# A change to a kernel

A Trainium2 kernel in Tile. Each change is traced through the code before it is run; then its result is given, and at the end why.

## The inputs

From the reference program:

~~~python
D_MODEL = 2048
BATCH = 1
SEQ = 256
DEPTH = 1
RET_HEADS = 8
RET_HEAD_DIM = 256
D_RET = RET_HEADS * RET_HEAD_DIM
CONV_GROUPS = 8
D_CONV = D_MODEL
CONV_WIDTH = 3
D_FF = 5632
CHUNK = 128
ROPE_BASE = 10000.0
EPS = 1e-6
N_BRANCHES = 2
IN_COLS = 4 * D_RET + 3 * D_CONV + N_BRANCHES * D_MODEL
kernel_name = "hybrid_retention_shortconv_convffn_adaln"
_drawn_inputs = setup_inputs
def setup_inputs(seed: int = 0) -> dict:
    key = jax.random.key(seed)
    ks = jax.random.split(key, 20)
    f32 = jnp.float32
    def nrm(k, shape, fan_in):
        return jax.random.normal(k, shape, f32) * (fan_in ** -0.5)
    x = jax.random.normal(ks[0], (BATCH, SEQ, D_MODEL), f32)
    c = jax.random.normal(ks[1], (BATCH, D_MODEL), f32)
    positions = jnp.broadcast_to(jnp.arange(SEQ, dtype=jnp.int32)[None, :], (BATCH, SEQ))
    return {
        "x": x,
        "c": c,
        "positions": positions,
        "norm1_g": 1.0 + 0.02 * jax.random.normal(ks[2], (DEPTH, D_MODEL), f32),
        "norm2_g": 1.0 + 0.02 * jax.random.normal(ks[3], (DEPTH, D_MODEL), f32),
        "w_ada": nrm(ks[4], (DEPTH, D_MODEL, 6 * D_MODEL), D_MODEL),
        "b_ada": 0.02 * jax.random.normal(ks[5], (DEPTH, 6 * D_MODEL), f32),
        "w_in": nrm(ks[6], (DEPTH, D_MODEL, IN_COLS), D_MODEL),
        "b_gate": 0.02 * jax.random.normal(ks[7], (DEPTH, N_BRANCHES * D_MODEL), f32),
        "w_sc": nrm(ks[8], (DEPTH, CONV_WIDTH, D_CONV), CONV_WIDTH),
        "w_ret_o": nrm(ks[9], (DEPTH, D_RET, D_MODEL), D_RET),
        "w_conv_o": nrm(ks[10], (DEPTH, D_CONV, D_MODEL), D_CONV),
        "w_mix_o": nrm(ks[11], (DEPTH, D_MODEL, D_MODEL), D_MODEL),
        "w_up": nrm(ks[12], (DEPTH, D_MODEL, D_FF), D_MODEL),
        "w_gate": nrm(ks[13], (DEPTH, D_MODEL, D_FF), D_MODEL),
        "w_ffconv": nrm(ks[14], (DEPTH, CONV_WIDTH, D_FF), CONV_WIDTH),
        "b_ffconv": 0.02 * jax.random.normal(ks[15], (DEPTH, D_FF), f32),
        "w_down": nrm(ks[16], (DEPTH, D_FF, D_MODEL), D_FF),
        "final_g": 1.0 + 0.02 * jax.random.normal(ks[17], (D_MODEL,), f32),
    }
def setup_inputs(seed=0):
    import zlib
    import numpy as np
    out = dict(_drawn_inputs(seed))
    spreads = {}
    factors = {'norm2_g': 4.788, 'b_gate': 8.0, 'b_ffconv': 8.0, 'final_g': 2.821}
    for name, (base, spread) in spreads.items():
        noise = np.random.default_rng([zlib.crc32(name.encode()), seed]).standard_normal(out[name].shape)
        drawn = base * np.exp(spread * noise) if base else spread * noise
        out[name] = __import__('jax').numpy.asarray(drawn.astype(out[name].dtype))
    for name, factor in factors.items():
        out[name] = (out[name] * factor).astype(out[name].dtype)
    return out
~~~

## The kernel

This version passes the check below.

~~~python
from contextlib import ExitStack
import numpy as np
import concourse.bass as bass
import concourse.tile as tile
from concourse import mybir
from concourse.masks import make_identity
from concourse._compat import with_exitstack
F32 = mybir.dt.float32
F32R = mybir.dt.float32r
I32 = mybir.dt.int32
BF16 = mybir.dt.bfloat16
AF = mybir.ActivationFunctionType
ALU = mybir.AluOpType
P = 128
S = 256
D = 2048
DFF = 5632
H = 8
KT = D // P
CB = 512
UK = 2
EPS = 1e-6
ROPE_BASE = 10000.0
INV_2PI_96 = 0xA2F9836E4E441529FC2757D1 >> 2
LOAD_AHEAD = 9
PREP_AHEAD = 2
IN_PSUM = (0,)
EARLY = "qk"
WHOLE = (1,)
ADA_QK, ADA_RET, ADA_CONV = 16, 21, 36
@with_exitstack
def tile_trunk_block(
    ctx: ExitStack,
    tc: tile.TileContext,
    x, c, positions, norm1_g, norm2_g, w_ada, b_ada, w_in, b_gate, w_sc,
    w_ret_o, w_conv_o, w_mix_o, w_up, w_gate, w_ffconv, b_ffconv, w_down,
    final_g, inv_freq, decay, out,
):
    nc = tc.nc
    x, positions, out = x[0], positions, out[0]
    w_ada, b_ada, w_in, b_gate, w_sc = w_ada[0], b_ada, w_in[0], b_gate[0], w_sc[0]
    w_ret_o, w_conv_o, w_mix_o = w_ret_o[0], w_conv_o[0], w_mix_o[0]
    w_up, w_gate, w_down = w_up[0], w_gate[0], w_down[0]
    w_ffconv, b_ffconv = w_ffconv[0], b_ffconv[0]
    const = ctx.enter_context(tc.tile_pool(name="const", bufs=1))
    big = ctx.enter_context(tc.tile_pool(name="big", bufs=14))
    wpool = ctx.enter_context(tc.tile_pool(name="wpool", bufs=3))
    work = ctx.enter_context(tc.tile_pool(name="work", bufs=5))
    small = ctx.enter_context(tc.tile_pool(name="small", bufs=3))
    ps_acc = ctx.enter_context(tc.tile_pool(name="ps_acc", bufs=6, space=bass.MemoryType.PSUM))
    ps_misc = ctx.enter_context(tc.tile_pool(name="ps_misc", bufs=2, space=bass.MemoryType.PSUM))
    serial = [0]
    def nm(s):
        serial[0] += 1
        return f"{s}_{serial[0]}"
    def acc_bank():
        return ps_acc.tile([P, 512], F32, tag="acc", name=nm("acc"))
    def misc_bank():
        return ps_misc.tile([P, 512], F32, tag="misc", name=nm("misc"))
    def blk8(name, shape, dtype):
        return big.tile(shape, dtype, tag="b8", name=nm(name))
    def w4(name, shape):
        return work.tile(shape, F32, tag="w4", name=nm(name))
    def act_blocks(name, n):
        return [blk8(name, [P, 4, 2, S], F32R) for _ in range(n)]
    def split(src, dst):
        nc.scalar.copy(dst[:, :, 0, :], src)
        nc.vector.tensor_tensor(
            dst[:, :, 1, :], src, dst[:, :, 0, :].bitcast(F32), op=ALU.subtract
        )
    ident = const.tile([P, P], F32, name="ident")
    make_identity(nc, ident)
    ones = const.tile([P, P], F32, name="ones")
    nc.gpsimd.memset(ones, 1.0)
    mhalf = const.tile([P, 8], F32, name="mhalf")
    nc.gpsimd.memset(mhalf, -0.5)
    warm = const.tile([P, 1], F32, name="warm")
    nc.vector.memset(warm, 0.0)
    nc.scalar.activation(warm, warm, AF.Sigmoid)
    x_tok = blk8("x_tok0", [P, D], F32), blk8("x_tok1", [P, D], F32)
    vec0 = w4("vec0", [P, P])
    nc.sync.dma_start(vec0[0:16, :], c[0].rearrange("(r k) -> r k", k=P))
    pos_i = small.tile([P, S], I32, tag="sb", name="pos_i")
    nc.sync.dma_start(pos_i, positions.to_broadcast([P, S]))
    ivf = const.tile([P, 1], F32, name="ivf")
    nc.sync.dma_start(ivf, inv_freq)
    for t in range(2):
        nc.sync.dma_start(x_tok[t], x[t * P:(t + 1) * P, :])
    def turned(vec, n, dst):
        pt = misc_bank()
        nc.tensor.transpose(pt[:, :n], vec[:n, :], ident[:n, :n])
        nc.vector.tensor_copy(dst, pt[:, :n])
        return dst
    c_raw = turned(vec0, 16, const.tile([P, KT], F32, name="c_raw"))
    c_act = const.tile([P, KT], F32, name="c_act")
    nc.scalar.activation(c_act, c_raw, AF.Sigmoid)
    nc.vector.tensor_mul(c_act, c_act, c_raw)
    cos_t = const.tile([P, S], F32, name="cos_t")
    sin_t = const.tile([P, S], F32, name="sin_t")
    def rotary_tables():
        magic = 1.5 * 2.0 ** 23
        parts = [float((INV_2PI_96 >> (84 - 12 * j)) & 0xFFF) * 2.0 ** (-12 * j - 12) for j in range(5)]
        v = nc.vector
        room = blk8("rotary", [P, 8, S], F32)
        ang, a_lo, turn, prod, near = (room[:, i, :] for i in range(5))
        v.tensor_copy(ang, pos_i)
        v.tensor_scalar_mul(ang, ang, ivf[:, 0:1])
        a_hi = small.tile([P, S], F32R, tag="ahi", bufs=1, name="a_hi")
        v.tensor_copy(a_hi, ang)
        v.tensor_sub(a_lo, ang, a_hi.bitcast(F32))
        def fraction(t):
            v.tensor_scalar(near, t, magic, magic, op0=ALU.add, op1=ALU.subtract)
            v.tensor_sub(t, t, near)
        first = True
        for a, whole, n in ((a_hi.bitcast(F32), 3, 5), (a_lo, 2, 4)):
            for j in range(n):
                if j < whole:
                    t = turn if first else prod
                    v.tensor_scalar_mul(t, a, parts[j])
                    fraction(t)
                    if not first:
                        v.tensor_add(turn, turn, prod)
                    first = False
                else:
                    v.scalar_tensor_tensor(turn, a, parts[j], turn, op0=ALU.mult, op1=ALU.add)
        fraction(turn)
        two_pi = 6.283185
        nc.scalar.activation(sin_t, turn, AF.Sin, scale=two_pi)
        v.tensor_scalar_add(turn, turn, 0.25)
        fraction(turn)
        nc.scalar.activation(cos_t, turn, AF.Sin, scale=two_pi)
    rotary_tables()
    def columns(rows, name):
        vec = w4(name, [P, P])
        r0 = 0
        for src in rows:
            v = src.rearrange("(r k) -> r k", k=P)
            nc.gpsimd.dma_start(vec[r0:r0 + v.shape[0], :], v)
            r0 += v.shape[0]
        dst = const.tile([P, r0], F32, name=name + "_t")
        return vec, r0, dst
    NF = DFF // P
    vec1 = columns([norm1_g[0], b_ada[0, 0:2 * D], norm2_g[0], b_ada[0, 3 * D:5 * D]], "vec1")
    vec2 = columns([b_gate, w_sc[0], w_sc[1], w_sc[2]], "vec2")
    vt1, vt2 = turned(*vec1), turned(*vec2)
    vt3 = turned(*columns([w_ffconv[0], w_ffconv[1]], "vec3"))
    vt4 = turned(*columns([w_ffconv[2], b_ffconv], "vec4"))
    n1, bias_sh1, bias_sc1 = vt1[:, 0:16], vt1[:, 16:32], vt1[:, 32:48]
    n2, bias_sh2, bias_sc2 = vt1[:, 48:64], vt1[:, 64:80], vt1[:, 80:96]
    bgate, wsc = vt2[:, 0:32], vt2[:, 32:80]
    wff0, wff1, wff2, bff = vt3[:, 0:NF], vt3[:, NF:2 * NF], vt4[:, 0:NF], vt4[:, NF:2 * NF]
    def rstd_of(parts, n, width, name):
        r = small.tile([P, 8], F32, tag="rstd", name=nm(name))
        nc.vector.tensor_scalar(r[:, :n], parts, 1.0 / width, EPS, op0=ALU.mult, op1=ALU.add)
        nc.gpsimd.tensor_tensor(r[:, :n], r[:, :n], mhalf[:, :n], op=ALU.pow)
        return r
    def sumsq(src, acc_col):
        junk = small.tile([P, 512], BF16, tag="junk", bufs=1, name=nm("junk"))
        n = src.shape[-1]
        nc.scalar.activation(junk[:, :n], src, AF.Square, accum_out=acc_col)
    ss_x = const.tile([P, 2, 4], F32, name="ss_x")
    diag = [w4("diag", [P, P]) for _ in range(2)]
    for t in range(2):
        for q in range(4):
            sumsq(x_tok[t][:, q * 512:(q + 1) * 512], ss_x[:, t, q:q + 1])
        ss_t = small.tile([P, 1], F32, tag="ss2", name=nm("ss_x2"))
        nc.vector.tensor_reduce(ss_t, ss_x[:, t], axis=mybir.AxisListType.X, op=ALU.add)
        r_x = rstd_of(ss_t, 1, D, "r_x")
        nc.vector.tensor_scalar_mul(diag[t], ident, r_x[:, 0:1])
    x_t = [blk8("x_t", [P, 8, S], F32) for _ in range(2)]
    for g in range(8):
        pt = misc_bank()
        for t in range(2):
            for k in range(2):
                kt = 2 * g + k
                nc.tensor.matmul(
                    pt[:, k * S + t * P:k * S + (t + 1) * P],
                    lhsT=x_tok[t][:, kt * P:(kt + 1) * P], rhs=diag[t], start=True, stop=True,
                )
        nc.scalar.copy(x_t[g // 4][:, 2 * (g % 4):2 * (g % 4) + 2, :].rearrange("p k s -> p (k s)"), pt)
    a1 = const.tile([P, KT], F32, name="a1")
    b1 = const.tile([P, KT], F32, name="b1")
    a2 = const.tile([P, KT], F32, name="a2")
    b2 = const.tile([P, KT], F32, name="b2")
    xn1 = act_blocks("xn1", 4)
    units = []
    later = []
    now = [0]
    def after(n, fn):
        later.append([now[0] + n, fn])
    class Call:
        def __init__(self, run=None, load=None):
            self.fn = {"run": run, "load": load}
        def load(self):
            if self.fn["load"]:
                self.fn["load"]()
        def prep(self):
            pass
        def run(self):
            if self.fn["run"]:
                self.fn["run"]()
    class Weights:
        def __init__(self, w, r0, c0, run, whole=False):
            self.w, self.r0, self.c0, self.run_, self.whole = w, r0, c0, run, whole
        def load(self):
            self.raw = wpool.tile([P, UK, CB], F32, tag="raw", bufs=6, name=nm("raw"))
            src = self.w[self.r0:self.r0 + UK * P, self.c0:self.c0 + CB]
            nc.sync.dma_start(self.raw, src.rearrange("(k p) n -> p k n", p=P))
        def prep(self):
            if self.whole:
                return
            self.hi = wpool.tile([P, UK, CB], F32R, tag="hi", name=nm("hi"))
            self.lo = wpool.tile([P, UK, CB], F32R, tag="lo", name=nm("lo"))
            nc.scalar.copy(self.hi, self.raw)
            nc.vector.tensor_tensor(self.lo, self.raw, self.hi.bitcast(F32), op=ALU.subtract)
        def run(self):
            self.run_(self)
    class Ada:
        def __init__(self, k0, nk, c0, c1, width, state, done, bias=False):
            self.k0, self.nk, self.c0, self.c1, self.width = k0, nk, c0, c1, width
            self.state, self.done, self.bias = state, done, bias
        def load(self):
            st, w = self.state, self.width
            if self.k0 == 0:
                st["acc"] = work.tile([P, 2, w], F32, tag="ada", bufs=2, name=nm("ada"))
                if self.bias:
                    nc.gpsimd.memset(st["acc"], 0.0)
                    nc.gpsimd.dma_start(st["acc"][0:1, :, :], self.cols(b_ada))
            self.raw = wpool.tile([P, self.nk, 2, w], F32, tag="raw", bufs=6, name=nm("raw"))
            for k in range(self.nk):
                r0 = (self.k0 + k) * P
                nc.sync.dma_start(self.raw[:, k], self.cols(w_ada[r0:r0 + P, :]))
        def cols(self, w):
            step = self.c1 - self.c0
            v = w[:, self.c0:self.c0 + 2 * step].rearrange("p (s n) -> p s n", s=2)
            return v[:, :, 0:self.width]
        def prep(self):
            acc = self.state["acc"]
            for k in range(self.nk):
                kt = self.k0 + k
                if kt == 0 and not self.bias:
                    nc.vector.tensor_scalar_mul(acc, self.raw[:, k], c_act[:, 0:1])
                    continue
                nc.vector.scalar_tensor_tensor(
                    acc, self.raw[:, k], c_act[:, kt:kt + 1], acc, op0=ALU.mult, op1=ALU.add
                )
            if self.k0 + self.nk == KT:
                self.done(acc)
        def run(self):
            pass
    def columns_of(acc, s0, n):
        ps = misc_bank()
        flat = acc.rearrange("p s n -> p (s n)")
        for i in range(n):
            nc.tensor.matmul(
                ps[:, i:i + 1], lhsT=flat[:, (s0 + i) * P:(s0 + i + 1) * P], rhs=ones[:, 0:1],
                start=True, stop=True,
            )
        return ps
    def shift_of(ps, b, bias, k0, n):
        nc.vector.tensor_tensor(b[:, k0:k0 + n], ps, bias[:, k0:k0 + n], op=ALU.add)
    def scale_of(ps, a, bias, norm, k0, n):
        sl = slice(k0, k0 + n)
        nc.vector.tensor_tensor(a[:, sl], ps, bias[:, sl], op=ALU.add)
        nc.vector.scalar_tensor_tensor(
            a[:, sl], a[:, sl], 1.0, norm[:, sl], op0=ALU.add, op1=ALU.mult)
    def products(ps, u, xt, k0, t, first, end):
        for k in range(UK):
            xk = xt(k0 + k)
            xh = xk[:, 0, t * P:(t + 1) * P]
            xl = xk[:, 1, t * P:(t + 1) * P]
            nc.tensor.matmul(ps, lhsT=xh, rhs=u.hi[:, k, :], start=k0 + k == first, stop=False)
            nc.tensor.matmul(ps, lhsT=xh, rhs=u.lo[:, k, :], start=False, stop=False)
            nc.tensor.matmul(ps, lhsT=xl, rhs=u.hi[:, k, :], start=False, stop=k0 + k == end - 1)
    def x_block(w, r0, c0, xt, nk, epilogue):
        st = {}
        def run_at(k0):
            def run(u):
                if k0 == 0:
                    st["ps"] = [acc_bank() for _ in range(2)]
                for t in range(2):
                    products(st["ps"][t], u, xt, k0, t, 0, nk)
                    if k0 + UK == nk:
                        epilogue(t, st["ps"][t])
            return run
        return [Weights(w, r0 + k0 * P, c0, run_at(k0)) for k0 in range(0, nk, UK)]
    def w_block(w, c0, xt, epilogue):
        st = {}
        def run_at(k0):
            def run(u):
                if k0 == 0:
                    st["ps"] = [acc_bank() for _ in range(4)]
                for i in range(4):
                    ps = st["ps"][i]
                    for k in range(UK):
                        xk = xt(k0 + k)
                        first, last = k0 + k == 0, k0 + k == KT - 1
                        nc.tensor.matmul(
                            ps, lhsT=u.hi[:, k, i * P:(i + 1) * P],
                            rhs=xk.rearrange("p h s -> p (h s)"), start=first, stop=False,
                        )
                        nc.tensor.matmul(
                            ps[:, 0:S], lhsT=u.lo[:, k, i * P:(i + 1) * P],
                            rhs=xk[:, 0, :], start=False, stop=last,
                        )
                    if last:
                        b = small.tile([P, S], F32, tag="sb", name=nm("sb"))
                        nc.scalar.copy(b, ps[:, S:2 * S])
                        epilogue(i, ps[:, 0:S], b)
            return run
        return [Weights(w, k0 * P, c0, run_at(k0)) for k0 in range(0, KT, UK)]
    def at(blocks):
        return lambda kt: blocks[kt // 4][:, kt % 4]
    xn1_at = at(xn1)
    chunks = [(0, 2), (2, 6), (6, 10), (10, 14), (14, 16)]
    def xn1_ready(k0, k1):
        def done(acc):
            n = k1 - k0
            ps = columns_of(acc, 0, 2 * n)
            shift_of(ps[:, 0:n], b1, bias_sh1, k0, n)
            scale_of(ps[:, n:2 * n], a1, bias_sc1, n1, k0, n)
            for k in range(k0, k1, 2):
                xk = x_t[k // 8][:, k % 8:k % 8 + 2, :]
                for i in range(2):
                    kt = k + i
                    nc.scalar.activation(
                        xk[:, i, :], xk[:, i, :], AF.Identity,
                        scale=a1[:, kt:kt + 1], bias=b1[:, kt:kt + 1],
                    )
                split(xk, xn1[k // 4][:, k % 4:k % 4 + 2])
        return done
    v_tok = [blk8("v_tok", [P, D], F32) for _ in range(2)]
    sg_tok = [blk8("sg_tok", [P, D], F32) for _ in range(2)]
    def in_block(col, e):
        return w_block(w_in, col, xn1_at, e)
    def whole_products(ps, u, k0, t, first, end):
        for k in range(k0, k0 + UK):
            nc.tensor.matmul(
                ps, lhsT=x_t[k // 8][:, k % 8, t * P:(t + 1) * P], rhs=u.raw[:, k - k0, :],
                start=k == first, stop=k == end - 1,
            )
    def start_block(j, in_psum, whole):
        dst = [(v_tok, sg_tok)[j // 4][t][:, (j % 4) * CB:(j % 4 + 1) * CB] for t in range(2)]
        st = {}
        def finish(t, ps, n):
            d = dst[t]
            if n == 0 and not in_psum:
                nc.scalar.copy(d, ps)
                return
            if not in_psum:
                nc.vector.tensor_tensor(d, ps, d, op=ALU.add)
            if n < len(chunks) - 1:
                return
            if j < 4:
                if in_psum:
                    nc.scalar.copy(d, ps)
            elif in_psum:
                nc.scalar.activation(d, ps, AF.Sigmoid)
                nc.vector.tensor_tensor(d, d, ps, op=ALU.mult)
            else:
                sig = work.tile([P, CB], F32, tag="xtmp", bufs=2, name=nm("sig"))
                nc.scalar.activation(sig, d, AF.Sigmoid)
                nc.vector.tensor_tensor(d, d, sig, op=ALU.mult)
        def run_at(n, k0):
            def run(u):
                c0, c1 = (0, KT) if in_psum else chunks[n]
                if k0 == c0:
                    st["ps"] = [acc_bank() for _ in range(2)]
                for t in range(2):
                    ps = st["ps"][t]
                    if whole:
                        whole_products(ps, u, k0, t, c0, c1)
                    else:
                        products(ps, u, xn1_at, k0, t, c0, c1)
                    if k0 + UK == chunks[n][1] and (not in_psum or k0 + UK == KT):
                        finish(t, ps, n)
            return run
        col = (2 + j // 4) * D + (j % 4) * CB
        return [[Weights(w_in, k0 * P, col, run_at(n, k0), whole) for k0 in range(*ch, UK)]
                for n, ch in enumerate(chunks)]
    def start_turned(col, done):
        st = {}
        def run_at(n, k0):
            def run(u):
                c0, c1 = chunks[n]
                if k0 == c0:
                    st["ps"] = [acc_bank() for _ in range(2)]
                if k0 == 0:
                    st["sum"] = w4("sum", [P, 4, S])
                for i in range(4):
                    ps = st["ps"][i // 2][:, (i % 2) * S:(i % 2 + 1) * S]
                    for k in range(UK):
                        xk = xn1_at(k0 + k)
                        wh, wl = (w[:, k, i * P:(i + 1) * P] for w in (u.hi, u.lo))
                        first = k0 + k == c0 and i % 2 == 0
                        last = k0 + k == c1 - 1 and i % 2 == 1
                        nc.tensor.matmul(ps, lhsT=wh, rhs=xk[:, 0, :], start=first, stop=False)
                        nc.tensor.matmul(ps, lhsT=wh, rhs=xk[:, 1, :], start=False, stop=False)
                        nc.tensor.matmul(ps, lhsT=wl, rhs=xk[:, 0, :], start=False, stop=last)
                    if k0 + UK == c1 and i % 2:
                        d = st["sum"][:, i - 1:i + 1, :].rearrange("p k s -> p (k s)")
                        if n == 0:
                            nc.scalar.copy(d, st["ps"][i // 2])
                        else:
                            nc.vector.tensor_tensor(d, st["ps"][i // 2], d, op=ALU.add)
                if k0 + UK == KT:
                    done(st["sum"])
            return run
        return [[Weights(w_in, k0 * P, col, run_at(n, k0)) for k0 in range(*ch, UK)]
                for n, ch in enumerate(chunks)]
    blocks = [start_block(j, j in IN_PSUM, j in WHOLE) for j in range(8)]
    ret0 = {}
    for key in EARLY:
        col = 0 if key == "q" else D
        blocks.append(start_turned(col, (lambda key: lambda x: rotate(x, ret0, key))(key)))
    def spread(seq, extra, tail=0):
        got, n, put = [], len(seq) - tail, 0
        for i, u in enumerate(seq):
            got.append(u)
            want = min(len(extra), -(-(i + 1) * len(extra) // n))
            got += extra[put:want]
            put = want
        return got
    seq = []
    for n, (k0, k1) in enumerate(chunks):
        st = {}
        width, c0 = (k1 - k0) * P, k0 * P
        nk = CB // width
        ada = [Ada(kt, nk, c0, D + c0, width, st, xn1_ready(k0, k1)) for kt in range(0, KT, nk)]
        units += spread(seq, ada, 2) if seq else ada
        seq = [u for b in blocks for u in b[n]]
    units += seq
    g1b = {}
    g2b = {}
    def bcast_done(store, half, name):
        def done(acc):
            if "t" not in store:
                store["t"] = blk8(name, [P, D], F32)
            for s in range(2):
                ps = misc_bank()
                nc.tensor.matmul(ps, lhsT=ones, rhs=acc[:, s, :], start=True, stop=True)
                c0 = (2 * half + s) * CB
                nc.scalar.copy(store["t"][:, c0:c0 + CB], ps)
        return done
    def vec_done(which, half):
        def done(acc):
            ps = columns_of(acc, 0, 8)
            if which == "shift":
                shift_of(ps[:, 0:8], b2, bias_sh2, 8 * half, 8)
            else:
                scale_of(ps[:, 0:8], a2, bias_sc2, n2, 8 * half, 8)
        return done
    def ada_units(m, half, done, bias=False):
        st = {}
        c0 = m * D + half * 2 * CB
        return [Ada(kt, 1, c0, c0 + CB, CB, st, done, bias) for kt in range(KT)]
    ada_mid = []
    for half in range(2):
        ada_mid += ada_units(3, half, vec_done("shift", half))
        ada_mid += ada_units(4, half, vec_done("scale", half))
    for half in range(2):
        ada_mid += ada_units(2, half, bcast_done(g1b, half, "g1b"), True)
    ada_ff = []
    for half in range(2):
        ada_ff += ada_units(5, half, bcast_done(g2b, half, "g2b"), True)
    def take(extra, n):
        got = extra[:n]
        del extra[:n]
        return got
    dec = {}
    y_t = []
    def wide(t, n):
        return t[:, None, :].to_broadcast([P, n, S])
    def rotate(xx, store, key):
        t1 = w4("rot", [P, 4, S])
        o = w4("rotated", [P, 4, S])
        nc.vector.tensor_tensor(t1, xx, wide(cos_t, 4), op=ALU.mult)
        nc.vector.tensor_tensor(xx, xx, wide(sin_t, 4), op=ALU.mult)
        nc.vector.tensor_tensor(o[:, 0::2, :], t1[:, 0::2, :], xx[:, 1::2, :], op=ALU.subtract)
        nc.vector.tensor_tensor(o[:, 1::2, :], t1[:, 1::2, :], xx[:, 0::2, :], op=ALU.add)
        store[key] = o
        if key == "k":
            after(2, store["next"])
    def rot_block(col, store, key):
        xs = {}
        def e(i, a, b):
            if i == 0:
                xs["x"] = w4("qk", [P, 4, S])
            nc.vector.tensor_tensor(xs["x"][:, i, :], a, b, op=ALU.add)
            if i == 3:
                rotate(xs["x"], store, key)
        return in_block(col, e)
    def retention(pair, st):
        def scores():
            st["pt"] = []
            for h2 in range(2):
                qh, kh = st["q"][:, 2 * h2:2 * h2 + 2, :], st["k"][:, 2 * h2:2 * h2 + 2, :]
                ps = misc_bank()
                for d in range(2):
                    nc.tensor.matmul(ps[:, 0:S], lhsT=kh[:, d, 0:P], rhs=qh[:, d, :],
                                     start=d == 0, stop=d == 1)
                for d in range(2):
                    nc.tensor.matmul(ps[:, S:S + P], lhsT=kh[:, d, P:S], rhs=qh[:, d, P:S],
                                     start=d == 0, stop=d == 1)
                pt = small.tile([P, S + P], F32, tag="pt", bufs=2, name=nm("pt"))
                hd = 2 * pair + h2
                nc.vector.tensor_tensor(pt[:, 0:S], ps[:, 0:S], dec["t"][:, hd, :], op=ALU.mult)
                nc.vector.tensor_tensor(pt[:, S:S + P], ps[:, S:S + P], dec["t"][:, hd, 0:P], op=ALU.mult)
                st["pt"].append(pt)
            after(2, mix)
        def mix():
            ss = small.tile([P, 4], F32, tag="ss", name=nm("ss"))
            yp = []
            for h2 in range(2):
                pt, hd = st["pt"][h2], 2 * pair + h2
                cols = slice(hd * S, (hd + 1) * S)
                ps = misc_bank()
                nc.tensor.matmul(ps[:, 0:S], lhsT=pt[:, 0:P], rhs=v_tok[0][:, cols], start=True, stop=True)
                nc.tensor.matmul(ps[:, S:2 * S], lhsT=pt[:, P:S], rhs=v_tok[0][:, cols], start=True, stop=False)
                nc.tensor.matmul(ps[:, S:2 * S], lhsT=pt[:, S:S + P], rhs=v_tok[1][:, cols], start=False, stop=True)
                for t in range(2):
                    sumsq(ps[:, t * S:(t + 1) * S], ss[:, 2 * h2 + t:2 * h2 + t + 1])
                yp.append(ps)
            r = rstd_of(ss, 4, S, "r_y")
            y = w4("y_tok", [P, 2, 2, S])
            for h2 in range(2):
                hd = 2 * pair + h2
                for t in range(2):
                    nc.vector.scalar_tensor_tensor(
                        y[:, t, h2, :], yp[h2][:, t * S:(t + 1) * S],
                        r[:, 2 * h2 + t:2 * h2 + t + 1],
                        sg_tok[t][:, hd * S:(hd + 1) * S], op0=ALU.mult, op1=ALU.mult,
                    )
            st["y"] = y
            after(3, turn)
        def turn():
            yb = blk8("y_t", [P, 4, 2, S], F32R)
            y_t.append(yb)
            y = st["y"]
            for g in range(2):
                ps = misc_bank()
                for k in range(2):
                    for t in range(2):
                        nc.tensor.transpose(
                            ps[:, k * S + t * P:k * S + (t + 1) * P],
                            y[:, t, g, k * P:(k + 1) * P], ident,
                        )
                split(ps.rearrange("p (k s) -> p k s", k=2), yb[:, 2 * g:2 * g + 2])
        st["next"] = scores
        return st
    def load_decay():
        dec["t"] = blk8("decay", [P, H, S], F32)
        tc.keep_in_program_order(nc.scalar.dma_start(dec["t"], decay))
    units.insert(len(units) - 8, Call(load_decay))
    seq = []
    for pair in range(4):
        st = retention(pair, ret0 if pair == 0 else {})
        if pair > 0 or "q" not in EARLY:
            seq += rot_block(pair * CB, st, "q")
        if pair > 0 or "k" not in EARLY:
            seq += rot_block(D + pair * CB, st, "k")
    units += spread(seq, take(ada_mid, ADA_QK))
    def gate_block(col, store, key):
        def e(i, a, b):
            if i == 0:
                store[key] = w4("gate", [P, 4, S])
            nc.vector.tensor_tensor(b, a, b, op=ALU.add)
            t = (col - 7 * D) // P + i
            nc.scalar.activation(store[key][:, i, :], b, AF.Sigmoid, bias=bgate[:, t:t + 1])
        return in_block(col, e)
    mixp = {}
    def ret_block(j, store):
        def e(i, a, b):
            if j % 2 == 0 and i == 0:
                mixp[j // 2] = blk8("mixp", [P, 8, S], F32)
            nc.vector.tensor_tensor(b, a, b, op=ALU.add)
            nc.vector.tensor_tensor(
                mixp[j // 2][:, (4 * j + i) % 8, :], b, store["g"][:, i, :], op=ALU.mult
            )
        return w_block(w_ret_o, j * CB, lambda kt: y_t[kt // 4][:, kt % 4], e)
    seq = []
    for j in range(4):
        st = {}
        seq += gate_block(7 * D + j * CB, st, "g")
        seq += ret_block(j, st)
    units += spread(seq, take(ada_mid, ADA_RET))
    conv_t = []
    def conv_blocks(j):
        st = {}
        def e_c(i, a, b):
            if i == 0:
                st["c"] = w4("cg", [P, 4, S])
            nc.vector.tensor_tensor(st["c"][:, i, :], a, b, op=ALU.add)
        def e_x(i, a, b):
            if i == 0:
                st["u"] = w4("u", [P, 4, S + 2])
                nc.gpsimd.memset(st["u"][:, :, 0:2], 0.0)
                st["y"] = w4("conv", [P, 4, S])
            nc.vector.tensor_tensor(b, a, b, op=ALU.add)
            u, y = st["u"][:, i, :], st["y"][:, i, :]
            nc.vector.tensor_tensor(u[:, 2:S + 2], st["c"][:, i, :], b, op=ALU.mult)
            t = 4 * j + i
            nc.scalar.mul(y, u[:, 2:S + 2], wsc[:, 32 + t:33 + t])
            nc.vector.scalar_tensor_tensor(
                y, u[:, 1:S + 1], wsc[:, 16 + t:17 + t], y, op0=ALU.mult, op1=ALU.add)
            nc.vector.scalar_tensor_tensor(
                y, u[:, 0:S], wsc[:, t:t + 1], y, op0=ALU.mult, op1=ALU.add)
        def e_b(i, a, b):
            nc.vector.tensor_tensor(b, a, b, op=ALU.add)
            y = st["y"][:, i, :]
            nc.vector.tensor_tensor(y, y, b, op=ALU.mult)
            if i == 3:
                yb = blk8("conv_t", [P, 4, 2, S], F32R)
                conv_t.append(yb)
                split(st["y"], yb)
        return (in_block(5 * D + j * CB, e_c) + in_block(6 * D + j * CB, e_x)
                + in_block(4 * D + j * CB, e_b))
    seq = []
    for j in range(4):
        seq += conv_blocks(j)
    units += spread(seq, take(ada_mid, ADA_CONV))
    mixed = []
    def conv_o_block(j, store):
        def e(i, a, b):
            nc.vector.tensor_tensor(b, a, b, op=ALU.add)
            g = store["g"][:, i, :]
            nc.vector.tensor_tensor(g, g, b, op=ALU.mult)
            nc.vector.tensor_tensor(g, g, mixp[j // 2][:, (4 * j + i) % 8, :], op=ALU.add)
            if i == 3:
                mb = blk8("mixed", [P, 4, 2, S], F32R)
                mixed.append(mb)
                split(store["g"], mb)
        return w_block(w_conv_o, j * CB, lambda kt: conv_t[kt // 4][:, kt % 4], e)
    seq = []
    for j in range(4):
        st = {}
        seq += gate_block(8 * D + j * CB, st, "g")
        seq += conv_o_block(j, st)
    units += spread(seq, ada_mid, 2)
    h_tok = {}
    ss_h = const.tile([P, 2, 4], F32, name="ss_h")
    def reload_x():
        for t in range(2):
            h_tok[t] = blk8("h_tok", [P, D], F32)
            nc.scalar.dma_start(h_tok[t], x[t * P:(t + 1) * P, :])
    def residual(j, t, ps, gate):
        cols = slice(j * CB, (j + 1) * CB)
        tmp = work.tile([P, CB], F32, tag="xtmp", bufs=2, name=nm("res"))
        nc.vector.tensor_tensor(tmp, ps, gate["t"][:, cols], op=ALU.mult)
        nc.vector.tensor_tensor(h_tok[t][:, cols], h_tok[t][:, cols], tmp, op=ALU.add)
    def mix_epilogue(j):
        def e(t, ps):
            residual(j, t, ps, g1b)
            sumsq(h_tok[t][:, j * CB:(j + 1) * CB], ss_h[:, t, j:j + 1])
        return e
    units.append(Call(reload_x))
    for j in range(4):
        units += x_block(w_mix_o, 0, j * CB, lambda kt: mixed[kt // 4][:, kt % 4], KT, mix_epilogue(j))
    xn2 = []
    def norm2():
        ss = small.tile([P, 2], F32, tag="ss2", name="ss_h2")
        nc.vector.tensor_reduce(ss, ss_h, axis=mybir.AxisListType.X, op=ALU.add)
        r = rstd_of(ss, 2, D, "r_h")
        for f in range(4):
            hn = w4("hn", [P, 2, CB])
            for t in range(2):
                nc.vector.tensor_scalar_mul(
                    hn[:, t, :], h_tok[t][:, f * CB:(f + 1) * CB], r[:, t:t + 1])
            xb = blk8("xn2", [P, 4, 2, S], F32R)
            xn2.append(xb)
            for g in range(2):
                ps = misc_bank()
                tmp = work.tile([P, 2, S], F32, tag="xtmp", bufs=2, name=nm("xtmp"))
                for k in range(2):
                    for t in range(2):
                        nc.tensor.transpose(
                            ps[:, k * S + t * P:k * S + (t + 1) * P],
                            hn[:, t, (2 * g + k) * P:(2 * g + k + 1) * P], ident,
                        )
                    kt = 4 * f + 2 * g + k
                    nc.vector.tensor_scalar(
                        tmp[:, k, :], ps[:, k * S:(k + 1) * S], a2[:, kt:kt + 1],
                        b2[:, kt:kt + 1], op0=ALU.mult, op1=ALU.add,
                    )
                split(tmp, xb[:, 2 * g:2 * g + 2])
    units.append(Call(norm2))
    ff_t = {}
    def ff_blocks(j):
        st = {}
        def e_g(i, a, b):
            if i == 0:
                st["g"] = w4("ffg", [P, 4, S + 2])
                nc.gpsimd.memset(st["g"][:, :, 0:2], 0.0)
                st["y"] = w4("ffy", [P, 4, S])
            g, y, t = st["g"][:, i, :], st["y"][:, i, :], 4 * j + i
            nc.vector.tensor_tensor(g[:, 2:S + 2], a, b, op=ALU.add)
            nc.scalar.activation(y, g[:, 2:S + 2], AF.Identity, scale=wff2[:, t:t + 1], bias=bff[:, t:t + 1])
            nc.vector.scalar_tensor_tensor(
                y, g[:, 1:S + 1], wff1[:, t:t + 1], y, op0=ALU.mult, op1=ALU.add)
            nc.vector.scalar_tensor_tensor(
                y, g[:, 0:S], wff0[:, t:t + 1], y, op0=ALU.mult, op1=ALU.add)
            if i == 3:
                sg = w4("ffs", [P, 4, S])
                nc.scalar.activation(sg, st["y"], AF.Sigmoid)
                nc.vector.tensor_tensor(st["y"], st["y"], sg, op=ALU.mult)
        def e_u(i, a, b):
            nc.vector.tensor_tensor(b, a, b, op=ALU.add)
            y = st["y"][:, i, :]
            nc.vector.tensor_tensor(y, y, b, op=ALU.mult)
            if i == 3:
                fb = blk8("ff_t", [P, 4, 2, S], F32R)
                ff_t[j] = fb
                split(st["y"], fb)
        xt = lambda kt: xn2[kt // 4][:, kt % 4]
        return w_block(w_gate, j * CB, xt, e_g) + w_block(w_up, j * CB, xt, e_u)
    ss_o = const.tile([P, 2, 4], F32, name="ss_o")
    fgb = {}
    def load_final():
        fgb["t"] = blk8("fgb", [P, D], F32)
        nc.scalar.dma_start(fgb["t"], final_g[None, :].to_broadcast([P, D]))
    def down_epilogue(j, final):
        def e(t, ps):
            residual(j, t, ps, g2b)
            if final:
                cols = slice(j * CB, (j + 1) * CB)
                sumsq(h_tok[t][:, cols], ss_o[:, t, j:j + 1])
                nc.vector.tensor_tensor(
                    h_tok[t][:, cols], h_tok[t][:, cols], fgb["t"][:, cols], op=ALU.mult)
        return e
    NB = DFF // CB
    cut = 6
    for b0, b1_, final in ((0, cut, False), (cut, NB, True)):
        seq = []
        for j in range(b0, b1_):
            seq += ff_blocks(j)
        units += seq if final else spread(seq, ada_ff)
        if final:
            units.append(Call(load_final))
        for j in range(4):
            units += x_block(
                w_down, b0 * CB, j * CB,
                (lambda b: lambda kt: ff_t[b + kt // 4][:, kt % 4])(b0),
                4 * (b1_ - b0), down_epilogue(j, final),
            )
    n = len(units)
    for i in range(-LOAD_AHEAD, n):
        if i + LOAD_AHEAD < n:
            units[i + LOAD_AHEAD].load()
        if i + PREP_AHEAD < n and i + PREP_AHEAD >= 0:
            units[i + PREP_AHEAD].prep()
        if i < 0:
            continue
        now[0] = i
        units[i].run()
        due = [f for when, f in later if when <= i]
        later[:] = [z for z in later if z[0] > i]
        for f in due:
            f()
    ss = small.tile([P, 2], F32, tag="ss2", name="ss_o2")
    nc.vector.tensor_reduce(ss, ss_o, axis=mybir.AxisListType.X, op=ALU.add)
    r = rstd_of(ss, 2, D, "r_o")
    for q in range(2):
        for t in range(2):
            cols = slice(q * 1024, (q + 1) * 1024)
            if q:
                nc.scalar.mul(h_tok[t][:, cols], h_tok[t][:, cols], r[:, t:t + 1])
            else:
                nc.vector.tensor_scalar_mul(h_tok[t][:, cols], h_tok[t][:, cols], r[:, t:t + 1])
            nc.sync.dma_start(out[t * P:(t + 1) * P, cols], h_tok[t][:, cols])
_INS = ['x', 'c', 'positions', 'norm1_g', 'norm2_g', 'w_ada', 'b_ada', 'w_in', 'b_gate', 'w_sc',
        'w_ret_o', 'w_conv_o', 'w_mix_o', 'w_up', 'w_gate', 'w_ffconv', 'b_ffconv', 'w_down', 'final_g']
def _constants():
    half = P
    inv = (ROPE_BASE ** (-np.arange(half, dtype=np.float64) / half)).astype(np.float32)
    gamma = 1.0 - 2.0 ** (-5.0 - np.arange(H, dtype=np.float64))
    diff = np.arange(S)[None, :] - np.arange(P)[:, None]
    dec = np.where(diff[:, None, :] >= 0,
                   gamma[None, :, None] ** np.maximum(diff, 0)[:, None, :], 0.0) / 16.0
    return {"inv_freq": inv[:, None].copy(), "decay": dec.astype(np.float32)}
def kernel(**inputs):
    import concourse.bacc as bacc
    from concourse.bass_utils import run_bass_kernel_spmd
    nc = bacc.Bacc("TRN2", target_bir_lowering=False, num_devices=1)
    arrays, args = {}, []
    given = {name: np.ascontiguousarray(inputs[name]) for name in _INS}
    given.update(_constants())
    for name, a in given.items():
        arrays[f"in_{name}"] = a
        args.append(nc.dram_tensor(f"in_{name}", a.shape, mybir.dt.from_np(a.dtype), kind="ExternalInput").ap())
    args.append(nc.dram_tensor("out", (1, S, D), F32, kind="ExternalOutput").ap())
    with tile.TileContext(nc) as tc:
        tile_trunk_block(tc, *args)
    r = run_bass_kernel_spmd(nc, [arrays], core_ids=[0])
    return r.results[0]["out"]
~~~

## The check

Each version is built for the chip and then run in the instruction-level simulator with its race detector on. The run must end, and the outputs must be finite and agree with the reference within bounds. A version can fail by a data race, a semaphore race, a deadlock, NaN or inf, wrong values, a read of memory that it has not written, or a refusal by the build. The simulator fills memory that was never written with NaN and refuses most reads of bytes that still belong to an earlier tile. Tile gives a tile its slot at its first write; tiles of one tag take their slots in the order in which the code first writes them, while other ready work may be reordered; a deadlock over slots is found when the kernel is built.

## Change 1, to the kernel above

~~~diff
--- before.py
+++ after.py
@@ -89,7 +89,7 @@
     def turned(vec, n, dst):
         pt = misc_bank()
         nc.tensor.transpose(pt[:, :n], vec[:n, :], ident[:n, :n])
-        nc.vector.tensor_copy(dst, pt[:, :n])
+        tc.keep_in_program_order(nc.vector.tensor_copy(dst, pt[:, :n]))
         return dst
     c_raw = turned(vec0, 16, const.tile([P, KT], F32, name="c_raw"))
     c_act = const.tile([P, KT], F32, name="c_act")
@@ -103,7 +103,7 @@
         v = nc.vector
         room = blk8("rotary", [P, 8, S], F32)
         ang, a_lo, turn, prod, near = (room[:, i, :] for i in range(5))
-        v.tensor_copy(ang, pos_i)
+        tc.keep_in_program_order(v.tensor_copy(ang, pos_i))
         v.tensor_scalar_mul(ang, ang, ivf[:, 0:1])
         a_hi = small.tile([P, S], F32R, tag="ahi", bufs=1, name="a_hi")
         v.tensor_copy(a_hi, ang)
@@ -142,9 +142,12 @@
     NF = DFF // P
     vec1 = columns([norm1_g[0], b_ada[0, 0:2 * D], norm2_g[0], b_ada[0, 3 * D:5 * D]], "vec1")
     vec2 = columns([b_gate, w_sc[0], w_sc[1], w_sc[2]], "vec2")
-    vt1, vt2 = turned(*vec1), turned(*vec2)
-    vt3 = turned(*columns([w_ffconv[0], w_ffconv[1]], "vec3"))
-    vt4 = turned(*columns([w_ffconv[2], b_ffconv], "vec4"))
+    vec3 = columns([w_ffconv[0], w_ffconv[1]], "vec3")
+    vec4 = columns([w_ffconv[2], b_ffconv], "vec4")
+    vt1, vt2, vt3, vt4 = (vec[2] for vec in (vec1, vec2, vec3, vec4))
+    def turn_vectors():
+        for vec in (vec1, vec2, vec3, vec4):
+            turned(*vec)
     n1, bias_sh1, bias_sc1 = vt1[:, 0:16], vt1[:, 16:32], vt1[:, 32:48]
     n2, bias_sh2, bias_sc2 = vt1[:, 48:64], vt1[:, 64:80], vt1[:, 80:96]
     bgate, wsc = vt2[:, 0:32], vt2[:, 32:80]
@@ -157,12 +160,12 @@
     def sumsq(src, acc_col):
         junk = small.tile([P, 512], BF16, tag="junk", bufs=1, name=nm("junk"))
         n = src.shape[-1]
-        nc.scalar.activation(junk[:, :n], src, AF.Square, accum_out=acc_col)
+        return nc.scalar.activation(junk[:, :n], src, AF.Square, accum_out=acc_col)
     ss_x = const.tile([P, 2, 4], F32, name="ss_x")
     diag = [w4("diag", [P, P]) for _ in range(2)]
     for t in range(2):
         for q in range(4):
-            sumsq(x_tok[t][:, q * 512:(q + 1) * 512], ss_x[:, t, q:q + 1])
+            tc.keep_in_program_order(sumsq(x_tok[t][:, q * 512:(q + 1) * 512], ss_x[:, t, q:q + 1]))
         ss_t = small.tile([P, 1], F32, tag="ss2", name=nm("ss_x2"))
         nc.vector.tensor_reduce(ss_t, ss_x[:, t], axis=mybir.AxisListType.X, op=ALU.add)
         r_x = rstd_of(ss_t, 1, D, "r_x")
@@ -430,6 +433,7 @@
         units += spread(seq, ada, 2) if seq else ada
         seq = [u for b in blocks for u in b[n]]
     units += seq
+    units.insert(4, Call(turn_vectors))
     g1b = {}
     g2b = {}
     def bcast_done(store, half, name):
~~~

### Trace

1. The diff, in order.
- `turned`: the PSUM-to-SBUF `tensor_copy` is wrapped in `tc.keep_in_program_order`; touches tag "misc" (2 banks) and const tiles.
- `rotary_tables`: the int32-to-fp32 copy of `pos_i` into `ang` is wrapped; touches `room` (tag "b8") and `pos_i` (tag "sb").
- Vectors: `vec3` and `vec4` are filled next to `vec1` and `vec2`; the four `turned` calls move into `turn_vectors`; `vt1`..`vt4` become `vec[2]`. Touches tag "w4" (pool `work`, bufs=5), tag "misc" and four const tiles.
- `sumsq` returns its instruction.
- The eight `sumsq(x_tok...)` activations are wrapped; tags "junk" and `ss_x`.
- `units.insert(4, Call(turn_vectors))` places the four transposes in the unit list.

2. The wrapper. `tc.keep_in_program_order(nc.scalar.dma_start(dec["t"], decay))` already appears in the code with an instruction as its argument. `sumsq` now returns the value of `nc.scalar.activation(...)`, so the eight new calls receive an instruction and not None. Other callers of `sumsq` ignore the return value. No operand changes.

3. Names. `columns` returns `vec, r0, dst`, so `vec[2]` is the const tile `dst`, the same object that `turned` returned before. The slices `n1`, `bias_sh1`, `bgate`, `wff0` and so on are views only, and reading starts later. `vec3` has 44+44 = 88 rows, `vec4` 88, `vec1` 16+32+16+32 = 96, `vec2` 32+48 = 80; all fit in 128 rows, and `turned` reads only `vec[:n]`. The comprehension variable and the loop variable `vec` stay local.

4. Do the first readers of `vt1` come after the turn? Chunk (0, 2) has width 256, so nk = 512/256 = 2 and 8 Ada units stand at indices 0 to 7 before the insert. With the Call at index 4, the last of them (k0 = 14) moves to index 8. Its `prep` is called at i = 6, and that calls `done(acc)`, which reads `bias_sh1`. `turn_vectors` runs at i = 4. The write is traced before the read, so Tile records the dependency. The const tiles are written in time, in program order.

5. Does the insert disturb later indices? `units.insert(len(units) - 8, Call(load_decay))` counts from the end. `Call.load` and `Call.prep` do nothing harmful here. `after` counts relative to `now[0]`. This place closes.

6. The "w4" slots. The pool is `work`, `bufs=5`, and `w4` passes tag "w4" with no own bufs, so five slots. First writes under that tag, in the code's order after the change:
- `vec0`: the load of `c`, slot 1.
- `vec1`, `vec2`, `vec3`, `vec4`: the gpsimd DMAs in `columns`, slots 2, 3, 4, 5.
- `diag[0]`: `nc.vector.tensor_scalar_mul(diag[t], ident, r_x[:, 0:1])` with t = 0.
- `diag[1]`: the same line with t = 1.
`vec0` is read only by the transpose in `turned(vec0, 16, ...)`, traced immediately, so slot 1 comes free and `diag[0]` gets it. `diag[1]` then needs a slot from one of `vec1`..`vec4` or from `diag[0]`.

7. Who frees those? The release of a tile depends on all its accessors. `vec1` is read by `nc.tensor.transpose(pt[:, :n], vec[:n, :], ident[:n, :n])`, now traced in unit 4's run; likewise the other three. `diag[0]` is read by the matmuls of all eight g trips. Question: can the scheduler simply lift the transpose of `vec1` ahead of the write of `diag[1]`? Its inputs, `vec1` and `ident`, are ready early and other ready work may be reordered, so the answer depends on its output bank.

8. The "misc" slots. `ps_misc` has bufs=2. First writes of that tag in the code's order: `pt` of `turned(vec0)`, then `pt` of g = 0, 1, ..., 7 in the `x_t` loop, and only then `pt` for `vec1` in `turn_vectors`. No Ada `done` comes before i = 4, and no load or prep at i below 4 takes a misc bank. So the transpose of `vec1` must wait until g = 7 has been given a bank.

9. The `x_t` loop by hand.
- g = 0: the t = 0 matmuls use `diag[0]` and first-write bank A. The t = 1 matmuls use `rhs=diag[1]` and cannot run. `nc.scalar.copy(x_t[...], pt)` reads all 512 columns, so bank A stays held.
- g = 1: even if its t = 0 matmuls go ahead, they take bank B, and its t = 1 matmuls also wait for `diag[1]`.
- g = 2: needs a third bank; A and B are not released. Middle trips and g = 7 never get a bank.
- `vec1`'s `pt` stands behind g = 7 in the same tag.

10. The cycle, closed: `diag[1]` needs a w4 slot; the slot needs the release of a `vec` tile (or of `diag[0]`); that release needs the transpose of the vec (or the g = 7 matmul on `diag[0]`); either needs a misc bank in order; the bank needs the copy of g = 0; that copy needs the matmul with `diag[1]`. No edge of this ring is a choice of priority. The alternative release of `diag[0]` needs the t = 0 matmuls of all eight trips, and the misc banks for those also need `diag[1]`.

11. Could the slots be assigned otherwise? If `diag[0]` were to claim its slot before `vec4`, the order within the tag would be broken, and the code writes `vec4` first. Size does not matter either: one tag's slots are counted in fives, whatever the tile's shape. In the old text `turned` of `vec1` and `vec2` came before the DMAs of `vec3`, and all four turns came before `diag`, so both diags found free slots and their misc banks preceded g = 0. The change removes exactly that property.

12. The remaining places. `ang` is written from `pos_i` in order, after its DMA and with no new tag user. The kept-in-order squares read `x_tok` on ScalarE and write `ss_x` and the "junk" slot; they are ordinary in-order work and neither free nor need a w4 slot. Space is unchanged, since no pool grew and the const tiles are the same four. Transposes to a misc bank write fp32 in [128, n] with n at most 96, inside one bank.

13. Weighing. Step 4 shows the values would be in place before their readers, so wrong values or an unwritten read are not what is met. The ring of step 10 holds on every schedule and needs only five w4 slots, two misc banks and the order of first writes. It would be found while the kernel is built, before any simulation, at the first write of `diag[1]`. The forecast is a deadlock over slots.

Verdict before the run: it deadlocks (chance of passing: 3 in 100).

### Result

The version deadlocked.

~~~text
DeadlockException: Deadlock detected!
Tile diag_11_165 (needed by I-193, InstTensorScalarPtr from kernel.py::172) is waiting for a slot of tag 'w4' of pool 'work' (bufs=5); all of that tag's slots are held by diag_10_164, vec1_6_143, vec2_7_149, vec3_8_155, vec4_9_159.
Tile misc_28_208 (needed by I-209, InstMatmult from kernel.py::179) is waiting for a slot of tag 'misc' of pool 'ps_misc' (bufs=2); all of that tag's slots are held by misc_26_196, misc_27_202.
Tile hi_91_438 (needed by I-440, InstTensorCopy from kernel.py::217) is waiting for a slot of tag 'hi' of pool 'wpool' (bufs=3); all of that tag's slots are held by hi_65_340, hi_77_382, hi_84_410.
Tile raw_104_492 (needed by I-493, InstDMACopy from kernel.py::211) is waiting for a slot of tag 'raw' of pool 'wpool' (bufs=6); all of that tag's slots are held by raw_101_473, raw_55_298, raw_73_369, raw_80_389, raw_87_417, raw_94_445.
If the tiles on a line above must be live at the same time, raise bufs= for their tag or give some of them another tag.
  line 795, in kernel: with tile.TileContext(nc) as tc:
~~~

## Trying a fix

Step 10 found this ring: diag_11_165 waits for 'w4', whose five slots are held by diag_10_164 and vec1_6_143 to vec4_9_159, while misc_28_208 waits behind two held banks. Moving the turns set it off; the diagonals must stop competing for w4, and two idle xtmp slots can hold them.

~~~diff
--- before.py
+++ after.py
@@ -163,5 +163,5 @@
         return nc.scalar.activation(junk[:, :n], src, AF.Square, accum_out=acc_col)
     ss_x = const.tile([P, 2, 4], F32, name="ss_x")
-    diag = [w4("diag", [P, P]) for _ in range(2)]
+    diag = [work.tile([P, P], F32, tag="xtmp", bufs=2, name=nm("diag")) for _ in range(2)]
     for t in range(2):
         for q in range(4):
~~~

The vectors and vec0 fill w4's five slots, and both diagonals take xtmp's two, so every x_t trip can finish and hand its misc bank on to turn_vectors. The first later xtmp tile, sig, is written after the x_t loop in program order, and the next w4 tile, sum, after unit 4. A diagonal's 512 bytes fit a 2048-byte slot, so space does not grow. The remaining risk is an ordering fault that the deadlock hid. Chance of passing: 90 in 100.

The patched version passed the check.

The run confirms that with the diagonals out of `w4` the build ends and the check passes; it was not run on a chip. The patch cures the fault and keeps every line of the change. It gives up only the independence of `xtmp`, where `sig` now waits for the diagonals' last matmuls. In the cause, "must stop competing for w4" is too strong: moving the four vectors to a tag of their own would also break the ring.

## Why change 1 failed

The deciding rule is Tile's: a slot is given at a tile's first write, in code order within a tag, and it is held until all the tile's accessors are done, here the last reader. Before the change, the four turns stood ahead of the diagonals and of the `x_t` loop in both tags. Each vector gave its `w4` slot back early, and no turn waited for a bank behind the loop.

On a chip. The build stops while the instructions are being ordered, so no program exists and nothing reaches a chip.

The trace in hindsight. The forecast was right, and by the real cause. Step 6 decided it by counting seven first writes against five slots, and steps 7 to 10 closed the ring through the two misc banks.

The recounts of steps 3 and 4 agree: rows 96, 80, 88 and 88; eight Ada units before the insert; the shifted unit 8 prepared at i = 6, after the turn at i = 4.

Step 2 rested partly on the unprinted body of `tc.keep_in_program_order`. The patched version keeps all of those wraps and passes, so they do not by themselves fail the check. It also keeps `units.insert(4, Call(turn_vectors))`, which supports steps 4 and 5.

To carry over. When the last reader of several tiles is moved later in the code, list the first writes of their tag up to that reader against `bufs`, and check whether the reader's own output slot comes, in its tag, behind work that needs one of those tiles' slots.
